# A change to a kernel

A Trainium2 kernel in raw Bass. Each change is traced through the code before it is run; then its result is given, and at the end why.

## The inputs

From the reference program:

~~~python
D_MODEL = 1024
BATCH = 1
SEQ = 1024
DEPTH = 2
GRID_W = 64
CTX_LEN = 256
ATT_HEADS = 8
ATT_KV_HEADS = 2
ATT_HEAD_DIM = 64
ATT_WIDTH = ATT_HEADS * ATT_HEAD_DIM
KV_WIDTH = ATT_KV_HEADS * ATT_HEAD_DIM
WINDOW = 128
BLOCK = 128
ROPE_BASE = 10000.0
M_HEADS = 4
M_HEAD_DIM = 128
M_WIDTH = M_HEADS * M_HEAD_DIM
CONV_K = 5
CHUNK = 128
N_DIR = 2
MIX_WIDTH = ATT_WIDTH + M_WIDTH
EPS = 1e-6
SPLIT_SIZES = (ATT_WIDTH, KV_WIDTH, KV_WIDTH, ATT_WIDTH, M_WIDTH, M_WIDTH, M_WIDTH, M_WIDTH, M_WIDTH, N_DIR * M_HEADS, N_DIR * M_HEADS)
IN_COLS = 2 * ATT_WIDTH + 2 * KV_WIDTH + 5 * M_WIDTH + 2 * N_DIR * M_HEADS
DEPTH_2 = 1
MIX_WIDTH_2 = D_MODEL
N_MIXERS = 4
GROUP_WIDTH = MIX_WIDTH_2 // N_MIXERS
ATT_HEADS_2 = 4
ATT_VDIM = GROUP_WIDTH // ATT_HEADS_2
ATT_QK = ATT_VDIM // 2
Q_BLOCK = 128
CONV_WIDTH = 31
CONV_GROUPS = 4
FNET_GROUPS = 4
SGU_CHUNK = 128
SGU_GROUPS = 4
D_FF = 4 * D_MODEL
A_COLS = 3 * GROUP_WIDTH
B_COLS = 2 * GROUP_WIDTH
C_COLS = GROUP_WIDTH
def setup_inputs(seed=0):
    out = dict(first_inputs(seed))
    for name, value in second_inputs(seed + 1).items():
        if name != "x":
            out[name + "_2"] = value
    return out
def setup_inputs(seed=0):
    import zlib
    import numpy as np
    out = dict(_drawn_inputs(seed))
    spreads = {}
    factors = {'norm_g': 4.315, 'conv_b': 24.695, 'sink': 8.0, 'head_g': 5.747}
    for name, (base, spread) in spreads.items():
        noise = np.random.default_rng([zlib.crc32(name.encode()), seed]).standard_normal(out[name].shape)
        drawn = base * np.exp(spread * noise) if base else spread * noise
        out[name] = __import__('jax').numpy.asarray(drawn.astype(out[name].dtype))
    for name, factor in factors.items():
        out[name] = (out[name] * factor).astype(out[name].dtype)
    return out
~~~

## The kernel

This version passes the check below. Parts that the changes do not touch are left out, as marked.

~~~python
from contextlib import ExitStack
import numpy as np
import concourse.bass as bass
from concourse import mybir
F32 = mybir.dt.float32
BF16 = mybir.dt.bfloat16
F16 = mybir.dt.float16
F32R = mybir.dt.float32r
ACT = mybir.ActivationFunctionType
ALU = mybir.AluOpType
AX_X = mybir.AxisListType.X
P = 128
D_MODEL = 1024
KT = D_MODEL // P
SEQ, CTX = 1024, 256
NX, NC = SEQ // P, CTX // P
NTOK = SEQ + CTX
NTILE = NX + NC
DEPTH = 2
HEADS, KV, DH = 8, 2, 64
MH, MD = 4, 128
MW = MH * MD
# ... lines 23 to 38 left out
SMALL = 3264
# ... lines 40 to 42 left out
        self.sem, self.base, self.n = sem, 0, 0
# ... lines 44 to 49 left out
def host_constants():
# ... lines 51 to 99 left out
    high, low = np.repeat([1, 1, 0, 0], 32), np.repeat([0, 0, 1, 1], 32)
    rows, four = np.arange(P)[:, None, None], np.arange(4)[None, :, None]
# ... lines 102 to 104 left out
    high, low = np.repeat([1, 0, 1, 0], 32), np.repeat([0, 1, 0, 1], 32)
    out["rep"] = np.concatenate([rep_q, np.stack([copy * high, copy * low], 1).astype(f)[:, None]], 1)
    return out
def pairs(eng, n, body):
    for t in range(2):
        body(t, t)
    with eng.Fori(1, n) as i:
        for u in range(2):
            body(2 * i + u, u)
def host_layout(inputs):
    f = np.float32
    def rows(w):
        return w.reshape(w.shape[0] // P, P, w.shape[1]).transpose(1, 0, 2)
# ... lines 118 to 120 left out
    def spread(v):
        return np.broadcast_to(v[None], (P,) + v.shape)
    i = {k: np.asarray(v) for k, v in inputs.items()}
    o = dict(host_constants())
# ... lines 125 to 132 stand in the diff
    for d in range(2):
# ... lines 134 to 140 left out
    for w in i["w_in"]:
        aq, ak, av, az, mq, mk, mv, mo, mz, mi, mf, _ = np.split(w, cut, 1)
# ... lines 143 to 145 left out
        w_ft.append(np.stack([rows(m) for m in [ak] + q + sum([np.split(m, 4, 1) for m in (az, mq, mk)], [])]))
# ... lines 147 to 150 left out
    two = {k[:-2]: v[0] for k, v in i.items() if k.endswith("_2") and k != "final_g_2"}
# ... lines 152 to 168 left out
        at = DH * (g % 2)
# ... lines 170 to 175 left out
def build(nc, A, out):
    with ExitStack() as ctx:
        def sb(name, shape, dt=F32):
            return ctx.enter_context(nc.sbuf_tensor(f"{name}_sb", shape, dt))
        ident = sb("ident", [P, P])
        rot = sb("rot", [P, P])
        small = sb("small", [P, SMALL])
# ... lines 183 to 186 left out
        scc = sb("scc", [P, KT, 2])
        mod = sb("mod", [P, 2, 2 * KT])
        norm_g = sb("norm_g", [P, DEPTH, KT])
        mod_scale = sb("mod_scale", [P, 2, KT])
        pick = small[:, 1024 + 3 * NTILE * 36:][:, 0:2 * P].rearrange("p (v m) -> p v m", v=2)
        gate_rows = small[:, 0:D_MODEL]
# ... lines 193 to 211 left out
        ARENA = 47700
        arena = sb("arena", [P, ARENA])
        arena_at = nc.sbuf_base - 4 * ARENA
        XH, XL, V_TM, TW, TS = 0, 10240, 20480, 22016, 38400
        QT, KR, CST, ROWS, TRIG, ROPE, ACC = 26112, 31232, 33920, 36504, 39064, 41112, 42904
# ... lines 217 to 222 left out
        def part(at, *shape):
            n = int(np.prod(shape))
            assert at + n <= ARENA, (at, shape)
            return shaped(arena[:, at:at + n], shape)
# ... lines 227 to 230 left out
        def apart(name, at, *shape):
            n = int(np.prod(shape))
            assert at + n <= ARENA, (at, shape)
            return shaped(nc.alloc_sbuf_tensor_at(f"{name}_sb", [P, n], F32, offset=arena_at + 4 * at)[:, :], shape)
# ... lines 235 to 250 stand in the diff
        q_t = part(QT, 4, NTILE, P)
# ... lines 252 to 290 left out
        gate, gate_c, final_g = part(ACC, D_MODEL), part(ACC + 1024, D_MODEL), part(ACC + 1024, D_MODEL)
        sq_junk = part(ROWS, D_MODEL)
        sq_last = part(ROWS + 1024, D_MODEL)
        ps = ctx.enter_context(nc.psum_tensor("ps", [P, 8, 512], F32))
# ... lines 295 to 376 left out
        x_dram = [A["xall"]] + [dram(f"x_{l + 1}", [NTILE, P, D_MODEL]) for l in range(DEPTH)]
        def layer_tiles(l):
            return NTILE if l < DEPTH - 1 else NX
        def first_block_layer(l, block, sems):
            def sem(name):
                sems.append(nc.alloc_semaphore(name=f"{name}_{l}"))
                return sems[-1]
# ... lines 384 to 387 left out
            const_ld = sem("const_ld")
            CONSTS = [(ident[:, :], "ident"), (rot[:, :], "rot"), (sel[:, :, :], "sel"), (tri[:, :, :], "tri"),
                      (cc[:, :, :], "cc"), (pick[64:66, :, :], "pick"), (norm_g[:, :, :], "norm_g"),
                      (conv_w[:, :, :, :], "conv_w"), (conv_b[:, :, :], "conv_b"), (gate_b[:, :, :], "gate_b"),
# ... lines 392 to 405 stand in the diff
            pads = sem_per_layer("pads")
# ... lines 407 to 432 left out
            p_w, p_fg = sem_per_layer("p_w"), sem_per_layer("p_fg")
# ... lines 434 to 440 stand in the diff
                    body(b, b, WIN, WIN)
                with eng.Fori(1, NX // 2 - 1) as i:
# ... lines 443 to 448 left out
            def tm_products():
                made = []
# ... lines 451 to 454 left out
            def tm_evacuated(i):
                of = tm_products()
# ... lines 457 to 459 left out
            def mlstm_steps(step, ctx_outputs):
                for j in range(NTILE):
                    tiles = (NX + j, NTILE - 1 - j) if j < NC else (j - NC, NX - 1 - (j - NC))
                    after = None if j == NTILE - 1 else NX + j + 1 if j < NC - 1 else j + 1 - NC
                    step(j, tiles, ctx_outputs or j >= NC, after, ctx_outputs or j >= NC - 1)
            @block.sync
            def _(sp):
# ... lines 467 to 484 stand in the diff
                    def store(i, b, t):
                        evacuated, n = tm_evacuated(i)
                        to, width = targets[b](t)
                        sp.wait_ge(evacuated, n)
# ... lines 489 to 500 stand in the diff
                                sp.dma_start(ft_raw[n % 2], A["w_ft"][l, n - 1]).then_inc(ft_w[l][n % 2], 16)
                        if i >= 3:
                            store(i - 3, *made[i - 3])
                    for i in range(TM_ALL - 3, TM_ALL):
                        store(i, *made[i])
                def ft(l):
                    sp.wait_ge(nt_tr, NTILE)
                    sp.dma_start(cos_t, A["cos"]).then_inc(ft_trig[l], 16)
                    sp.dma_start(sin_t, A["sin"]).then_inc(ft_trig[l], 16)
# ... lines 510 to 531 left out
                def mlstm(l):
# ... lines 533 to 537 left out
                    def step(j, tiles, outputs, next_tile, next_outputs):
# ... lines 539 to 544 left out
                        if j == 1:
                            sp.wait_ge(a_out[l], nt)
                            sp.dma_start(w_out, A["w_out"][l]).then_inc(p_w[l], 16)
                    mlstm_steps(step, nt > NX)
                def output(l):
                    nt = layer_tiles(l)
                    if l == DEPTH - 1:
                        sp.dma_start(final_g, A["final_g"]).then_inc(p_fg[l], 16)
                    sp.wait_ge(m_h[l], 2 * nt)
                    sp.wait_ge(m_del[l], 2 * NTILE)
                    sp.wait_ge(m_w[l], 2 * nt)
# ... lines 556 to 562 stand in the diff
                        sp.dma_start(x_dram[l + 1][t], x_new[u]).then_inc(p_store[l][u], 16)
                    def next_loads(t, u):
                        sp.wait_ge(p_hz[l], t + 1)
# ... lines 566 to 584 stand in the diff
                norm_tm(l)
                ft(l)
                attention(l)
                mlstm(l)
# ... lines 589 to 610 stand in the diff
                                           start=True, stop=True)
                    mm.then_inc(gt_mm, 1)
                def norm_tm(l):
                    def turn(t):
                        u = t % 2
                        pe.wait_ge(nt_xs, t + 1)
                        if t >= 2:
                            pe.wait_ge(nt_ev_act, t - 1)
                            pe.wait_ge(nt_ev_dve, t - 1)
                        for k in range(KT):
                            mm = pe.transpose(ps[:, 2 * u + k // 4, (k % 4) * P:(k % 4 + 1) * P],
                                              xt[t % 3][:, k * P:(k + 1) * P], ident[:, :])
# ... lines 623 to 629 stand in the diff
                            pe.wait_ge(*tm_evacuated(i - 4))
                        for k in range(KT):
                            at, hi, lo = ps[:, 4 + i % 4, 0:TM_WIDTH[b]], xn_hi[:, k, t, :], xn_lo[:, k, t, :]
                            pe.matmul(at, hi, tm_hi[b][:, k, :], start=k == 0, stop=False)
# ... lines 634 to 648 stand in the diff
                        pe.wait_ge(*tm_evacuated(i))
                    pe.wait_ge(nt_ev_act, NTILE)
                    pe.wait_ge(nt_ev_dve, NTILE)
# ... lines 652 to 655 left out
                    def tile(n, ntok):
# ... lines 657 to 660 left out
                        for c, at in enumerate(range(0, ntok, 512)):
                            size = min(512, ntok - at)
                            for k in range(KT):
                                to, hi, lo = ps[:, 3 * u + c, 0:size], ft_hi[u][:, k, :], ft_lo[u][:, k, :]
# ... lines 665 to 836 left out
                def output(l):
                    nt = layer_tiles(l)
                    def turn(t, u):
                        pe.wait_ge(p_hz[l], t + 1)
                        if not isinstance(t, int) or t >= 2:
                            pe.wait_ge(p_ev[l], t - 1)
                        for j in range(MH):
                            mm = pe.transpose(ps[:, 4 + u, j * P:(j + 1) * P], h_z[u][:, j * P:(j + 1) * P], ident[:, :])
                        mm.then_inc(p_tr[l], 1)
# ... lines 846 to 856 left out
                    def product(t, u):
                        pe.wait_ge(p_ev[l], t + 1)
                        pe.wait_ge(p_att[l], t - 1)
                        pe.wait_ge(p_gated[l], t - 1)
                        for c in range(2):
                            for k in range(KT):
# ... lines 863 to 868 stand in the diff
                    pe.wait_ge(m_h[l], 2 * nt)
                    pe.wait_ge(m_c[l], 2 * NTILE)
                    turn(0, 0)
                    turn(1, 1)
# ... lines 873 to 888 stand in the diff
# ... lines 889 to 892 left out
            def _(dve):
                def bcast(col, n):
                    return col.unsqueeze(2).to_broadcast([col.shape[0], col.shape[1], n])
                def setup():
# ... lines 897 to 899 left out
# ... lines 900 to 905 stand in the diff
                    dve.tensor_scalar(stat[:, 1, c:c + 1], stat[:, 0, c:c + 1], 1.0 / D_MODEL, EPS, ALU.mult, ALU.add).then_inc(nt_ms, 1)
                    dve.wait_ge(nt_rs, t + 1)
                    dve.tensor_scalar(xt[t % 3], xt[t % 3], stat[:, 2, c:c + 1], None, ALU.mult).then_inc(nt_xs, 1)
# ... lines 909 to 931 stand in the diff
                    dve.wait_ge(gt_mm, 1)
                    dve.wait_ge(mqk_out[0], 16 * MH)
                    for v in range(n_v):
# ... lines 935 to 952 stand in the diff
                            dve.wait_ge(tm_out[i % 4], 16 * (i // 4))
                        got = ps[:, 4 + i % 4, :]
                        if b == 1:
                            ins = dve.tensor_copy(tm_st[i % 4], got)
                        else:
                            dve.tensor_copy(tm_st[i % 4][:, 0:MD], got[:, 0:MD])
# ... lines 959 to 982 stand in the diff
# ... lines 983 to 987 left out
                def low_ft(n):
                    u = n % 2
                    dve.wait_ge(ft_w_hi, n)
                    dve.tensor_tensor(ft_lo[u], ft_raw[u], ft_hi[u].bitcast(F32), ALU.subtract).then_inc(ft_w_lo, 1)
# ... lines 992 to 1147 left out
                    def rows(g):
                        return slice(g * DH, (g + 1) * DH)
# ... lines 1150 to 1240 left out
                def output(l):
                    nt = layer_tiles(l)
                    def heads_norm(t, u):
# ... lines 1244 to 1253 left out
                    def residual(t, u, gate):
# ... lines 1255 to 1262 left out
                        dve.tensor_tensor(x_new[u], gated, x_in[u], ALU.add).then_inc(p_new[l], 1)
                        if l == DEPTH - 1:
                            dve.wait_ge(f_sq, t + 1)
                            dve.tensor_scalar(stat[:, 1, 4:5], stat[:, 0, 4:5], 1.0 / D_MODEL, EPS, ALU.mult, ALU.add).then_inc(f_ms, 1)
                            dve.wait_ge(f_rs, t + 1)
                            dve.scalar_tensor_tensor(out=x_new[u], in0=x_new[u], scalar=stat[:, 2, 4:5], in1=final_g,
                                                     op0=ALU.mult, op1=ALU.mult).then_inc(f_x, 1)
                    if l == DEPTH - 1:
# ... lines 1271 to 1287 stand in the diff
                mlstm(l)
                output(l)
            @block.scalar
            def _(act):
                def modulation():
                    if l == 0:
                        act.wait_ge(const_ld, CONST_ALL)
                        act.activation(scc[:, :, :], cc[:, :, :], ACT.Silu).then_inc(silu_c, 1)
                def high_tm(b):
                    act.wait_ge(tm_w[b], 16)
                    act.activation(tm_hi[b], tm_raw[b], ACT.Copy).then_inc(tm_w_hi, 1)
                def high_ft(n):
                    u = n % 2
                    act.wait_ge(ft_w[l][u], 16 * ((n + 1) // 2))
                    act.activation(ft_hi[u], ft_raw[u], ACT.Copy).then_inc(ft_w_hi, 1)
                def norm_tm(l):
                    def squares(t):
                        act.wait_ge(nt_ld[t % 3], 16 * (t // 3) + 16)
# ... lines 1306 to 1324 stand in the diff
                            act.wait_ge(tm_out[i % 4], 16 * (i // 4))
                        if b == 0:
                            ins = act.activation(tm_st[i % 4], ps[:, 4 + i % 4, :], ACT.Silu)
# ... lines 1328 to 1348 stand in the diff
                            evacuate(i, b)
# ... lines 1350 to 1631 left out
            def sem(name):
                sems.append(nc.alloc_semaphore(name=f"{name}_{number}"))
                return sems[-1]
# ... lines 1635 to 1666 left out
            xn_hi, xn_lo = sem("xn_hi"), sem("xn_lo")
# ... lines 1668 to 1684 left out
                def load_x(t, u):
                    if not isinstance(t, int) or t >= 2:
                        sp.wait_ge(x_ld[u], 8 * (t - u) if not isinstance(t, int) else 16 * (t // 2))
                    sp.dma_start(x_res[:, t, :], x_dram[DEPTH][t]).then_inc(x_ld[u], 16)
# ... lines 1689 to 1715 left out
                def next_loads(g, u):
                    sp.wait_ge(up_mm, FT * g)
                    load_up(g + 1, 1 - u)
                    sp.wait_ge(dn_mm, 16 * g)
                    load_down(g)
# ... lines 1721 to 1736 left out
                def store(t, u):
                    sp.wait_ge(out_ready, t + 1)
                    sp.dma_start(out[t], out_s[u]).then_inc(out_st[u], 16)
# ... lines 1740 to 2019 left out
                def scale_rows(n, xs, t, u):
                    s = norm_sems[n]
                    mean_square(n, t)
                    dve.wait_ge(s["rs"], t + 1)
                    if not isinstance(t, int) or t >= 2:
                        dve.wait_ge(s["tr"], t - 1)
                    dve.tensor_scalar(xs[u], x_res[:, t, :], stat[:, 2, bass.ds(t, 1)], None, ALU.mult).then_inc(s["xs"], 1)
# ... lines 2027 to 2134 left out
                    def residual(t, u):
                        dve.wait_ge(wo_mm, t + 1)
                        dve.tensor_tensor(x_res[:, t, :], x_res[:, t, :], ps_flat[:, 2048 + 1024 * u:3072 + 1024 * u], ALU.add).then_inc(x_add, 1)
# ... lines 2138 to 2225 left out
                def high(t):
                    s = norm_sems["2"]
                    act.wait_ge(s["ev_act"], t + 1)
                    act.wait_ge(s["ev_dve"], t + 1)
                    for n in range(2):
                        ins = act.activation(xn2_hi[n][:, :, bass.ts(t, P)], xn2_raw[:, 4 * n:4 * n + 4, bass.ts(t, P)], ACT.Copy)
                    ins.then_inc(xn_hi, 1)
# ... lines 2233 to 2296 left out
                    def evacuate(s, h):
                        act.wait_ge(d_t, s + 1)
                        act.activation(w_t[h % 2].rearrange("p n q -> p (n q)"), ps_flat[:, 2048:3072], ACT.Copy).then_inc(d_t_act, 1)
# ... lines 2300 to 2427 left out
                    def low(t):
                        pool.wait_ge(xn_hi, t + 1)
                        for n in range(2):
                            cols = bass.ts(t, P)
                            ins = pool.tensor_tensor(xn2_lo[n][:, :, cols], xn2_raw[:, 4 * n:4 * n + 4, cols], xn2_hi[n][:, :, cols].bitcast(F32),
                                                     ALU.subtract)
                        ins.then_inc(xn_lo, 1)
# ... lines 2435 to 2493 left out
~~~

## The check

Each version is built for the chip and then run in the instruction-level simulator with its race detector on. The run must end, and the outputs must be finite and agree with the reference within bounds. A version can fail by a data race, a semaphore race, a deadlock, NaN or inf, wrong values, a read of memory that it has not written, or a refusal by the build. The simulator fills memory that was never written with NaN and refuses most reads of bytes that still belong to an earlier tile.

## Change 1, to the kernel above

~~~diff
--- before.py
+++ after.py
@@ -125,8 +125,12 @@
     o["wmask"] = (o["wmask"].view(np.uint32) >> 16).astype(np.uint16)
     o["xall"] = np.concatenate([i["x"][0], i["ctx"][0]], 0).reshape(NTILE, P, D_MODEL)
     o["cc"] = np.stack([cols(i["c"][0]), cols(i["c_ctx"])], 2)
-    o["w_ada"] = np.stack([np.stack([rows(w[:, 512 * b:512 * b + 512]) for b in range(6)]) for w in i["w_ada"]])
-    o["b_ada"] = np.broadcast_to(i["b_ada"][None], (2,) + i["b_ada"].shape)
+    o["w_ada"] = i["w_ada"].reshape(DEPTH, KT, P, 3 * D_MODEL)
+    b_ada = np.zeros((DEPTH, P, 2, 512), f)
+    for n in range(6):
+        for v in range(2):
+            b_ada[:, 32 * (n % 4) + v, n // 4] = i["b_ada"][:, 512 * n:512 * (n + 1)]
+    o["b_ada"] = b_ada
     o["norm_g"], o["conv_b"], o["head_g"] = cols(i["norm_g"]), cols(i["conv_b"]), cols(i["head_g"])
     o["conv_w"] = cols(i["conv_w"]).transpose(0, 1, 3, 2)
     gate = np.zeros((36, DEPTH, 2), f)
@@ -235,16 +239,19 @@
         xn_hi, xn_lo = rounded("xn1_hi", XH, KT, NTILE, P), rounded("xn1_lo", XL, KT, NTILE, P)
         xn_hi_flat, xn_lo_flat = [x.rearrange("p k t n -> p k (t n)") for x in (xn_hi, xn_lo)]
         v_tm = part(V_TM, NTILE + 2, P)
-        ada_w = [part(XH + 4096 * u, KT, 512) for u in range(2)]
-        ada_b, mod_rows = arena[0:2, XL:XL + 3 * D_MODEL], arena[0:2, XL + 3 * D_MODEL:XL + 5 * D_MODEL]
+        ada_first = ([part(XL + 2048 * u, 2 * D_MODEL) for u in range(4)], [part(TW + at, D_MODEL) for at in (3072, 7168)],
+                     small[:, 1024:2048].rearrange("p (n m) -> p n m", n=2), part(XL + 9216, 512))
+        ada_late = [part(ROWS + 2048 + 2048 * u, 2 * D_MODEL) for u in range(2)]
+        ada_next = (ada_late, [w[:, 0:D_MODEL] for w in ada_late], part(ACC + 2048, 2, 512), part(ACC + 3072, 512))
         tm_raw = [part(TW + 8192 * (b % 2), KT, n) for b, n in enumerate(TM_WIDTH)]
         tm_lo = [rounded(f"tm_lo{b}", TW + 8192 * (b % 2), KT, n) for b, n in enumerate(TM_WIDTH)]
         tm_hi = [rounded(f"tm_hi{b}", TW + 8192 * (b % 2) + 4096, KT, n) for b, n in enumerate(TM_WIDTH)]
         xt = [part(TS + 1024 * u, D_MODEL) for u in range(3)]
-        xf = [apart(f"xf{u}", TS + 3072 + 1024 * u, KT, P) for u in range(2)]
+        xm = [apart(f"xm{u}", TS + 3072 + 2048 * u, KT, 2 * P) for u in range(2)]
+        x_hat = part(XH, KT, NTILE, P)
         gates_tm = part(TS + 3072, NTILE, 4, 32)
-        junk = part(TS + 5120, D_MODEL)
-        tm_st = [part(TS + 6144 + 512 * u, MW) for u in range(4)]
+        junk = part(V_TM, D_MODEL)
+        tm_st = [part(TS + 7168 + 512 * u, MW) for u in range(4)]
         ft_raw = [part(TW + 2048 * u, KT, P) for u in range(2)]
         ft_lo = [rounded(f"ft_lo{u}", TW + 2048 * u, KT, P) for u in range(2)]
         ft_hi = [rounded(f"ft_hi{u}", TW + 2048 * u + 1024, KT, P) for u in range(2)]
@@ -392,14 +399,17 @@
                       (head_g[:, :, :], "head_g"), (sink[:, :, :], "sink")]
             CONST_ALL = 16 * len(CONSTS)
             setup_dve = sem("setup_dve")
-            ada_ld, ada_use = [sem(f"ada_ld{u}") for u in range(2)], sem("ada_use")
-            silu_c, ada_b_ld, ada_row = sem("silu_c"), sem("ada_b_ld"), sem("ada_row")
-            mod_tr, mod_col, ada_done = sem("mod_tr"), sem("mod_col"), sem("ada_done")
+            silu_c = sem("silu_c")
+            def ada_sems(when, bufs):
+                made = {n: sem(f"ada_{n}_{when}") for n in ("use", "b_ld", "row", "tr", "mod")}
+                return {**made, "ld": [sem(f"ada_ld{u}_{when}") for u in range(bufs)]}
+            ada_own = ada_sems("own", 4) if l == 0 else None
+            ada_after = ada_sems("after", 2) if l < DEPTH - 1 else None
             gt_mm, gt_ev = sem("gt_mm"), sem("gt_ev")
             tm_w, tm_w_hi, tm_w_lo = [sem(f"tm_w{b}") for b in range(4)], sem("tm_w_hi"), sem("tm_w_lo")
             nt_ld = [sem(f"nt_ld{u}") for u in range(3)]
             nt_sq, nt_ms, nt_rs, nt_xs, nt_tr = [sem(n) for n in ("nt_sq", "nt_ms", "nt_rs", "nt_xs", "nt_tr")]
-            nt_ev_act, nt_ev_dve, nt_hi, nt_lo = [sem(n) for n in ("nt_ev_act", "nt_ev_dve", "nt_hi", "nt_lo")]
+            nt_ev_act, nt_ev_dve, nt_mod, nt_hi, nt_lo = [sem(n) for n in ("nt_ev_act", "nt_ev_dve", "nt_mod", "nt_hi", "nt_lo")]
             tm_mm, tm_ev_act, tm_ev_dve = sem("tm_mm"), sem("tm_ev_act"), sem("tm_ev_dve")
             tm_out = [sem(f"tm_out{u}") for u in range(4)]
             gt_zero = sem("gt_zero")
@@ -434,7 +444,7 @@
             p_x, p_o, p_z, p_store = [sem_per_slot(n) for n in ("p_x", "p_o", "p_z", "p_store")]
             p_sig, p_sum, p_hg, p_sq, p_ms, p_rs, p_hn, p_hz, p_tr, p_ev, p_att, p_mm, p_gated, p_new = [sem_per_layer(n) for n in (
                 "p_sig", "p_sum", "p_hg", "p_sq", "p_ms", "p_rs", "p_hn", "p_hz", "p_tr", "p_ev", "p_att", "p_mm", "p_gated", "p_new")]
-            f_sq, f_ms, f_rs, f_x = sem("f_sq"), sem("f_ms"), sem("f_rs"), sem("f_x")
+            f_sq, f_ms, f_rs, f_x = [sem(n) for n in ("f_sq", "f_ms", "f_rs", "f_x")] if l == DEPTH - 1 else 4 * [None]
             def query_blocks(eng, body):
                 nt = layer_tiles(l)
                 for b in range(2):
@@ -467,18 +477,36 @@
                 if l == 0:
                     for view, name in CONSTS:
                         sp.dma_start(view, A[name]).then_inc(const_ld, 16)
+                def load_main(of, s, bufs, k):
+                    n = len(bufs)
+                    if k >= n:
+                        sp.wait_ge(s["use"], k - n + 1)
+                    sp.dma_start(bufs[k % n], A["w_ada"][of, k][:, 0:2 * D_MODEL]).then_inc(s["ld"][k % n], 16)
+                def load_gate(of, s, bufs, k):
+                    sp.wait_ge(s["use"], KT + max(0, k - 1))
+                    sp.dma_start(bufs[k % 2], A["w_ada"][of, k][:, 2 * D_MODEL:]).then_inc(s["ld"][k % 2], 16)
+                def load_x(t):
+                    if t >= 3:
+                        sp.wait_ge(nt_tr, t - 2)
+                    sp.dma_start(xt[t % 3], x_dram[l][t]).then_inc(nt_ld[t % 3], 16)
                 def modulation():
-                    sp.dma_start(ada_b, A["b_ada"][:, l, :]).then_inc(ada_b_ld, 16)
-                    for n in range(6):
-                        if n >= 2:
-                            sp.wait_ge(ada_use, n - 1)
-                        sp.dma_start(ada_w[n % 2], A["w_ada"][l, n]).then_inc(ada_ld[n % 2], 16)
-                        if n == 1:
-                            for u in range(3):
-                                sp.dma_start(xt[u], x_dram[l][u]).then_inc(nt_ld[u], 16)
-                            sp.dma_start(tm_raw[0], A["w_tm0"][l]).then_inc(tm_w[0], 16)
+                    for t in range(3):
+                        load_x(t)
+                    if l == 0:
+                        sp.dma_start(ada_first[2], A["b_ada"][l]).then_inc(ada_own["b_ld"], 16)
+                        for k in range(4):
+                            load_main(l, ada_own, ada_first[0], k)
+                    sp.dma_start(tm_raw[0], A["w_tm0"][l]).then_inc(tm_w[0], 16)
+                    if l == 0:
+                        for k in range(4, KT):
+                            load_main(l, ada_own, ada_first[0], k)
+                            load_x(k - 1)
                 def norm_tm(l):
+                    if l == 0:
+                        load_x(7)
                     sp.dma_start(tm_raw[1], A["w_tm1"][l]).then_inc(tm_w[1], 16)
+                    for t in range(8 if l == 0 else 3, NTILE):
+                        load_x(t)
                     targets = (lambda t: (z_dram[l][t], MW), lambda t: (o_dram[l][t], MW),
                                lambda t: (mv_dram[l][t, :, 0:3, :].rearrange("p h d -> p (h d)"), 3 * MD),
                                lambda t: (mv_dram[l][t, :, 3, :], MD))
@@ -489,12 +517,11 @@
                         sp.dma_start(to, tm_st[i % 4][:, 0:width]).then_inc(tm_out[i % 4], 16)
                     made = tm_products()
                     for i, (b, t) in enumerate(made):
-                        if b == 0 and t + 3 < NTILE:
-                            sp.wait_ge(nt_tr, t + 1)
-                            sp.dma_start(xt[t % 3], x_dram[l][t + 3]).then_inc(nt_ld[t % 3], 16)
                         if t == 0 and b in (1, 2):
                             sp.wait_ge(tm_mm, i)
                             sp.dma_start(tm_raw[b + 1], A[f"w_tm{b + 1}"][l]).then_inc(tm_w[b + 1], 16)
+                        if l == 0 and b == 1 and t < KT:
+                            load_gate(l, ada_own, ada_first[1], t)
                         if t == 0 and b == 3:
                             sp.wait_ge(tm_mm, i)
                             for n in (1, 2):
@@ -556,7 +583,7 @@
                     def load(t, u):
                         sp.dma_start(o_in[u], o_dram[l][t]).then_inc(p_o[l][u], 16)
                         sp.dma_start(z_in[u], z_dram[l][t]).then_inc(p_z[l][u], 16)
-                    def load_x(t, u):
+                    def load_in(t, u):
                         sp.dma_start(x_in[u], x_dram[l][t]).then_inc(p_x[l][u], 16)
                     def store(t, u):
                         sp.wait_ge(p_new[l], t + 1) if l == 0 else sp.wait_ge(f_x, t + 1)
@@ -566,19 +593,32 @@
                         load(t + 2, u)
                     for t in range(2):
                         load(t, t)
-                        load_x(t, t)
+                        load_in(t, t)
+                    if l < DEPTH - 1:
+                        sp.dma_start(ada_next[2], A["b_ada"][l + 1]).then_inc(ada_after["b_ld"], 16)
+                        for k in range(2):
+                            load_main(l + 1, ada_after, ada_next[0], k)
                     next_loads(0, 0)
-                    with sp.Fori(0, NX // 2 - 2) as i:
-                        for u in range(2):
-                            next_loads(2 * i + u + 1, 1 - u)
-                            store(2 * i + u, u)
-                            load_x(2 * i + u + 2, u)
+                    for t in range(NX - 4):
+                        next_loads(t + 1, 1 - t % 2)
+                        if l < DEPTH - 1:
+                            if t < 3:
+                                load_main(l + 1, ada_after, ada_next[0], 2 * t + 2)
+                                load_main(l + 1, ada_after, ada_next[0], 2 * t + 3)
+                            else:
+                                for k in range(2):
+                                    load_gate(l + 1, ada_after, ada_next[1], k)
+                        store(t, t % 2)
+                        load_in(t + 2, t % 2)
                     for t in range(NX - 4, nt):
                         if t + 3 < nt:
                             next_loads(t + 1, (t + 1) % 2)
                         store(t, t % 2)
                         if t + 2 < nt:
-                            load_x(t + 2, t % 2)
+                            load_in(t + 2, t % 2)
+                        if l < DEPTH - 1 and t < NX - 1:
+                            for k in (2 * (t - 3), 2 * (t - 3) + 1):
+                                load_gate(l + 1, ada_after, ada_next[1], k)
                     for u in range(2):
                         sp.wait_ge(p_store[l][u], 16 * (nt // 2))
                 modulation()
@@ -589,22 +629,28 @@
                 output(l)
             @block.tensor
             def _(pe):
-                def modulation():
-                    if l == 0:
-                        pe.wait_ge(silu_c, 1)
-                        pe.wait_ge(const_ld, CONST_ALL)
-                    for n in range(6):
-                        pe.wait_ge(ada_ld[n % 2], 16 * (n // 2 + 1))
-                        for k in range(KT):
-                            mm = pe.matmul(ps[0:2, n, :], scc[:, k, :], ada_w[n % 2][:, k, :], start=k == 0, stop=k == KT - 1)
-                        mm.then_inc(ada_use, 1)
-                    pe.wait_ge(ada_row, 4)
-                    for f in range(2 * KT):
-                        mm = pe.transpose(ps[:, 6, 2 * f:2 * f + 2], mod_rows[:, f * P:(f + 1) * P], ident[0:2, 0:2])
-                    mm.then_inc(mod_tr, 1)
+                def ada_main(s, bufs, k, bank):
+                    n = len(bufs)
+                    pe.wait_ge(s["ld"][k % n], 16 * (k // n) + 16)
+                    for j in range(4):
+                        mm = pe.matmul(ps[32 * j:32 * j + 2, bank, :], scc[:, k, :], bufs[k % n][:, 512 * j:512 * (j + 1)],
+                                       start=k == 0, stop=k == KT - 1)
+                    mm.then_inc(s["use"], 1)
+                def ada_gate(s, bufs, k, bank):
+                    pe.wait_ge(s["ld"][k % 2], 16 * (KT // len(s["ld"])) + 16 * (k // 2) + 16)
+                    for j in range(2):
+                        mm = pe.matmul(ps[32 * j:32 * j + 2, bank, :], scc[:, k, :], bufs[k % 2][:, 512 * j:512 * (j + 1)],
+                                       start=k == 0, stop=k == KT - 1)
+                    mm.then_inc(s["use"], 1)
+                def ada_turn(s, rows, bank):
+                    pe.wait_ge(s["row"], 5)
+                    for f in range(4):
+                        mm = pe.transpose(ps[:, bank, f * P:(f + 1) * P], rows[:, f * P:(f + 1) * P], ident[:, :])
+                    mm.then_inc(s["tr"], 1)
                 def spread_gates(l):
                     pe.wait_ge(ft_ev[l], F_TILES)
-                    pe.wait_ge(ada_row, 6)
+                    if l == 0:
+                        pe.wait_ge(ada_own["row"], 7)
                     for v in range(2 if l < DEPTH - 1 else 1):
                         for n in range(2):
                             mm = pe.matmul(ps[:, 4 + 2 * v + n, :], pick[64:66, v, :], gate_rows[64:66, 512 * n:512 * (n + 1)],
@@ -623,7 +669,7 @@
                         mm.then_inc(nt_tr, 1)
                     def product(i, b, t):
                         if b == 0:
-                            pe.wait_ge(nt_lo, t + 1)
+                            pe.wait_ge(nt_lo, t // 2 + 1)
                         if t == 0:
                             pe.wait_ge(tm_w_lo, b + 1)
                         if i >= 4:
@@ -634,15 +680,32 @@
                             pe.matmul(at, hi, tm_lo[b][:, k, :], start=False, stop=False)
                             mm = pe.matmul(at, lo, tm_hi[b][:, k, :], start=False, stop=k == KT - 1)
                         mm.then_inc(tm_mm, 1)
-                    pe.wait_ge(ada_done, 1)
-                    turn(0)
-                    turn(1)
+                    if l == 0:
+                        pe.wait_ge(const_ld, CONST_ALL)
+                        turn(0)
+                        turn(1)
+                        pe.wait_ge(silu_c, 1)
+                        ada_main(ada_own, ada_first[0], 0, 6)
+                        turn(2)
+                        for k in range(1, 5):
+                            ada_main(ada_own, ada_first[0], k, 6)
+                        for k in range(5, KT):
+                            turn(k - 2)
+                            ada_main(ada_own, ada_first[0], k, 6)
+                        ada_turn(ada_own, ada_first[3], 7)
+                        turned_x = 6
+                    else:
+                        for t in range(3):
+                            turn(t)
+                        turned_x = 3
                     for i, (b, t) in enumerate(tm_products()):
-                        if b == 0 and t + 2 < NTILE:
-                            turn(t + 2)
+                        if b == 0 and t + turned_x < NTILE:
+                            turn(t + turned_x)
                         if b == 1 and t == 0:
-                            pe.wait_ge(nt_lo, NTILE)
+                            pe.wait_ge(nt_lo, NTILE // 2)
                         product(i, b, t)
+                        if l == 0 and b == 1 and 1 <= t <= KT:
+                            ada_gate(ada_own, ada_first[1], t - 1, 0)
                 def ft(l):
                     nt = layer_tiles(l)
                     for i in range(TM_ALL - 4, TM_ALL):
@@ -863,6 +926,16 @@
                                 mm = pe.matmul(ps[:, 2 * u + c, :], mix_st[u][:, k, :], w_out[:, k, 512 * c:512 * (c + 1)],
                                                start=k == 0, stop=k == KT - 1)
                         mm.then_inc(p_mm[l], 1)
+                    def modulation(t):
+                        if l < DEPTH - 1:
+                            if t < 4:
+                                for k in (2 * t, 2 * t + 1):
+                                    ada_main(ada_after, ada_next[0], k, 6)
+                            elif t < 8:
+                                if t == 4:
+                                    ada_turn(ada_after, ada_next[3], 7)
+                                for k in (2 * t - 8, 2 * t - 7):
+                                    ada_gate(ada_after, ada_next[1], k, 6)
                     pe.wait_ge(p_w[l], 16)
                     for t in range(2):
                         first_half(t, t)
@@ -873,16 +946,12 @@
                     second_half(0, 0)
                     second_half(1, 1)
                     turn(2, 0)
-                    last = NX // 2 if nt > NX else NX // 2 - 1
-                    with pe.Fori(1, last) as i:
-                        turn(2 * i + 1, 1)
-                        product(2 * i, 0)
-                        turn(2 * i + 2, 0)
-                        product(2 * i + 1, 1)
-                    turn(nt - 1, 1)
-                    product(nt - 2, 0)
-                    product(nt - 1, 1)
-                modulation()
+                    modulation(0)
+                    for t in range(2, nt):
+                        if t + 1 < nt:
+                            turn(t + 1, (t + 1) % 2)
+                        product(t, t % 2)
+                        modulation(t - 1)
                 norm_tm(l)
                 ft(l)
                 spread_gates(l)
@@ -900,6 +969,29 @@
                     dve.wait_ge(const_ld, CONST_ALL)
                     dve.tensor_copy(ident_bf[:, :], ident[:, :]).then_inc(setup_dve, 1)
                     dve.tensor_scalar(neg_sink[:, :, :], sink[:, :, :], -1.0, None, ALU.mult).then_inc(setup_dve, 1)
+                def rows_of(s, of, rows, bias, bank):
+                    dve.memset(rows, 0.0).then_inc(s["row"], 1)
+                    dve.wait_ge(s["row"], 1)
+                    dve.wait_ge(s["b_ld"], 16)
+                    dve.wait_ge(s["use"], KT)
+                    for j in range(4):
+                        at = slice(32 * j, 32 * j + 2)
+                        dve.tensor_tensor(rows[at, :], ps[at, bank, :], bias[at, 0, :], ALU.add).then_inc(s["row"], 1)
+                def columns_of(s, of, bank):
+                    dve.wait_ge(s["tr"], 1)
+                    if of == 0:
+                        dve.wait_ge(const_ld, CONST_ALL)
+                    got = ps[:, bank, :].rearrange("p (f j v) -> p v j f", f=4, j=4)
+                    dve.tensor_copy(mod[:, :, :].rearrange("p v (j f) -> p v j f", j=4), got[:, 0:2]).then_inc(s["mod"], 1)
+                    dve.wait_ge(s["mod"], 1)
+                    dve.scalar_tensor_tensor(out=mod_scale[:, :, :], in0=mod[:, :, KT:2 * KT], scalar=1.0,
+                                             in1=norm_g[:, of, :].unsqueeze(1).to_broadcast([P, 2, KT]), op0=ALU.add, op1=ALU.mult).then_inc(s["mod"], 1)
+                def gate_rows_of(s, bias, bank):
+                    dve.wait_ge(s["use"], 2 * KT)
+                    for j in range(2):
+                        at = slice(32 * j, 32 * j + 2)
+                        dve.tensor_tensor(gate_rows[64:66, 512 * j:512 * (j + 1)], ps[at, bank, :], bias[at, 1, :], ALU.add)\
+                            .then_inc(s["row"], 1)
                 def scale_rows(t):
                     c = t % 8
                     dve.wait_ge(nt_sq, t + 1)
@@ -909,23 +1001,6 @@
                 def low_tm(b):
                     dve.wait_ge(tm_w_hi, b + 1)
                     dve.tensor_tensor(tm_lo[b], tm_raw[b], tm_hi[b].bitcast(F32), ALU.subtract).then_inc(tm_w_lo, 1)
-                def modulation():
-                    for t in range(3):
-                        scale_rows(t)
-                    low_tm(0)
-                    dve.wait_ge(ada_b_ld, 16)
-                    for n in range(6):
-                        dve.wait_ge(ada_use, n + 1)
-                        to = mod_rows[:, 512 * n:512 * (n + 1)] if n < 4 else gate_rows[64:66, 512 * (n - 4):512 * (n - 3)]
-                        dve.tensor_tensor(to, ps[0:2, n, :], ada_b[:, 512 * n:512 * (n + 1)], ALU.add).then_inc(ada_row, 1)
-                    dve.wait_ge(mod_tr, 1)
-                    if l == 0:
-                        dve.wait_ge(const_ld, CONST_ALL)
-                    got = ps[:, 6, 0:4 * KT].rearrange("p (k v) -> p v k", v=2)
-                    dve.tensor_copy(mod[:, :, :], got).then_inc(mod_col, 1)
-                    dve.wait_ge(mod_col, 1)
-                    dve.scalar_tensor_tensor(out=mod_scale[:, :, :], in0=mod[:, :, KT:2 * KT], scalar=1.0,
-                                             in1=norm_g[:, l, :].unsqueeze(1).to_broadcast([P, 2, KT]), op0=ALU.add, op1=ALU.mult).then_inc(ada_done, 1)
                 def spread_gates(l):
                     n_v = 2 if l < DEPTH - 1 else 1
                     dve.wait_ge(ft_mm[l], F_TILES)
@@ -935,18 +1010,23 @@
                         ins = dve.tensor_copy((gate, gate_c)[v], ps_flat[:, 2048 + 1024 * v:3072 + 1024 * v])
                     ins.then_inc(gt_ev, 1)
                 def norm_tm(l):
-                    def modulate(t):
-                        u, v = t % 2, int(t >= NX)
+                    def keep(t):
                         dve.wait_ge(nt_tr, t + 1)
-                        if t >= 2:
-                            dve.wait_ge(nt_lo, t - 1)
-                        for k in range(4, KT):
-                            ins = dve.tensor_scalar(xf[u][:, k, :], ps[:, 2 * u + 1, (k - 4) * P:(k - 3) * P],
+                        dve.tensor_copy(x_hat[:, 4:8, t, :], ps[:, 2 * (t % 2) + 1, :].rearrange("p (k n) -> p k n", k=4)).then_inc(nt_ev_dve, 1)
+                    def modulate(p):
+                        v = int(2 * p >= NX)
+                        dve.wait_ge(nt_ev_act, 2 * p + 2)
+                        dve.wait_ge(nt_ev_dve, 2 * p + 2)
+                        if p >= 2:
+                            dve.wait_ge(nt_lo, p - 1)
+                        for k in range(KT):
+                            ins = dve.tensor_scalar(xm[p % 2][:, k, :].rearrange("p (t n) -> p t n", t=2), x_hat[:, k, 2 * p:2 * p + 2, :],
                                                     mod_scale[:, v, k:k + 1], mod[:, v, k:k + 1], ALU.mult, ALU.add)
-                        ins.then_inc(nt_ev_dve, 1)
-                    def low(t):
-                        dve.wait_ge(nt_hi, t + 1)
-                        dve.tensor_tensor(xn_lo[:, :, t, :], xf[t % 2], xn_hi[:, :, t, :].bitcast(F32), ALU.subtract).then_inc(nt_lo, 1)
+                        ins.then_inc(nt_mod, 1)
+                    def low(p):
+                        dve.wait_ge(nt_hi, p + 1)
+                        dve.tensor_tensor(xn_lo[:, :, 2 * p:2 * p + 2, :].rearrange("p k t n -> p k (t n)"), xm[p % 2],
+                                          xn_hi[:, :, 2 * p:2 * p + 2, :].rearrange("p k t n -> p k (t n)").bitcast(F32), ALU.subtract).then_inc(nt_lo, 1)
                     def evacuate(i, b, t):
                         dve.wait_ge(tm_mm, i + 1)
                         if i >= 4:
@@ -959,24 +1039,60 @@
                             dve.tensor_copy(v_tm[:, t + 1 if t < NX else t + 2, :], got[:, MD:MD + P])
                             ins = dve.tensor_copy(gates_tm[:, t, :, 0:MH], got[:, MD + P:MD + P + 4 * MH].rearrange("p (n h) -> p n h", n=4))
                         ins.then_inc(tm_ev_dve, 1)
+                    if l == 0:
+                        for t in range(3):
+                            scale_rows(t)
+                        for t in range(3):
+                            keep(t)
+                        for t in range(3, 6):
+                            scale_rows(t)
+                            keep(t)
+                        low_tm(0)
+                        rows_of(ada_own, 0, ada_first[3], ada_first[2], 6)
+                        columns_of(ada_own, 0, 7)
+                        dve.wait_ge(ada_own["mod"], 2)
+                        modulate(0)
+                        scale_rows(6)
+                        low(0)
+                        keep(6)
+                        scale_rows(7)
+                        modulate(1)
+                        low(1)
+                        for t in range(7, NTILE):
+                            keep(t)
+                            if t + 1 < NTILE:
+                                scale_rows(t + 1)
+                            if t < 9:
+                                modulate(t - 5)
+                                low(t - 5)
+                        modulate(4)
+                        low(4)
+                        low_tm(1)
+                    else:
+                        scale_rows(0)
+                        scale_rows(1)
+                        for t in range(NTILE):
+                            if t + 2 < NTILE:
+                                scale_rows(t + 2)
+                            keep(t)
+                            if t == 0:
+                                low_tm(0)
+                            if t % 2:
+                                modulate(t // 2)
+                                low(t // 2)
+                            if t == 6:
+                                low_tm(1)
+                    dve.wait_ge(nt_lo, NTILE // 2)
                     dve.memset(v_tm[:, 0, :], 0.0)
                     dve.memset(v_tm[:, NX + 1, :], 0.0).then_inc(pads[l], 1)
-                    modulate(0)
-                    for t in range(NTILE):
-                        if t + 1 < NTILE:
-                            modulate(t + 1)
-                        low(t)
-                        if t + 3 < NTILE:
-                            scale_rows(t + 3)
-                        if t == 5:
-                            low_tm(1)
-                    dve.wait_ge(nt_lo, NTILE)
                     dve.memset(gates_tm, 0.0).then_inc(gt_zero, 1)
                     for i, (b, t) in enumerate(tm_products()):
                         if b == 1:
                             evacuate(i, b, t)
                             if t == 4:
                                 low_tm(2)
+                            if l == 0 and t == 9:
+                                gate_rows_of(ada_own, ada_first[2], 0)
                         if b == 2 and t == 4:
                             low_tm(3)
                         if b == 3:
@@ -1271,17 +1387,18 @@
                         dve.wait_ge(p_fg[l], 16)
                     for t in range(3):
                         heads_norm(t, t % 2)
-                    def tile(t, u):
-                        heads_norm(t + 3, 1 - u)
-                        residual(t, u, gate)
-                    pairs(dve, NX // 2 - 2, tile)
-                    for t in range(NX - 4, nt):
+                    for t in range(nt):
                         if t + 3 < nt:
                             heads_norm(t + 3, (t + 3) % 2)
+                        if l < DEPTH - 1 and t == 4:
+                            rows_of(ada_after, l + 1, ada_next[3], ada_next[2], 6)
+                        if l < DEPTH - 1 and t == 5:
+                            columns_of(ada_after, l + 1, 7)
                         residual(t, t % 2, gate if t < NX else gate_c)
+                    if l < DEPTH - 1:
+                        gate_rows_of(ada_after, ada_next[2], 6)
                 if l == 0:
                     setup()
-                modulation()
                 norm_tm(l)
                 ft(l)
                 attention(l)
@@ -1306,19 +1423,12 @@
                         if t > 0:
                             act.wait_ge(nt_sq, t)
                         act.activation(junk, xt[t % 3], ACT.Square, accum_out=stat[:, 0, t % 8:t % 8 + 1]).then_inc(nt_sq, 1)
-                    def modulate(t):
-                        u, v = t % 2, int(t >= NX)
+                    def keep(t):
                         act.wait_ge(nt_tr, t + 1)
-                        if t >= 2:
-                            act.wait_ge(nt_lo, t - 1)
-                        for k in range(4):
-                            ins = act.activation(xf[u][:, k, :], ps[:, 2 * u, k * P:(k + 1) * P], ACT.Identity,
-                                                 bias=mod[:, v, k:k + 1], scale=mod_scale[:, v, k:k + 1])
-                        ins.then_inc(nt_ev_act, 1)
-                    def high(t):
-                        act.wait_ge(nt_ev_act, t + 1)
-                        act.wait_ge(nt_ev_dve, t + 1)
-                        act.activation(xn_hi[:, :, t, :], xf[t % 2], ACT.Copy).then_inc(nt_hi, 1)
+                        act.activation(x_hat[:, 0:4, t, :], ps[:, 2 * (t % 2), :].rearrange("p (k n) -> p k n", k=4), ACT.Copy).then_inc(nt_ev_act, 1)
+                    def high(p):
+                        act.wait_ge(nt_mod, p + 1)
+                        act.activation(xn_hi[:, :, 2 * p:2 * p + 2, :].rearrange("p k t n -> p k (t n)"), xm[p % 2], ACT.Copy).then_inc(nt_hi, 1)
                     def evacuate(i, b):
                         act.wait_ge(tm_mm, i + 1)
                         if i >= 4:
@@ -1328,21 +1438,46 @@
                         else:
                             ins = act.activation(tm_st[i % 4][:, 0:3 * MD], ps[:, 4 + i % 4, 0:3 * MD], ACT.Copy)
                         ins.then_inc(tm_ev_act, 1)
+                    nt = layer_tiles(l)
                     for t in range(3):
                         squares(t)
-                    high_tm(0)
-                    act.wait_ge(ada_done, 1)
-                    nt = layer_tiles(l)
-                    for t in range(NTILE + 2):
-                        if t < NTILE:
-                            modulate(t)
-                            high(t)
+                    if l == 0:
+                        for t in range(3):
+                            keep(t)
+                        for t in range(3, 6):
+                            squares(t)
+                            keep(t)
+                        high_tm(0)
+                        for t in range(6, 9):
+                            squares(t)
+                        high(0)
+                        keep(6)
+                        squares(9)
+                        high(1)
+                        for t in range(7, NTILE):
+                            keep(t)
+                            evacuate(t - 7, 0)
+                            if t < 9:
+                                high(t - 5)
+                        high(4)
+                        high_tm(1)
+                        for t in range(3, nt):
+                            evacuate(t, 0)
+                    else:
+                        for t in range(NTILE):
+                            keep(t)
                             if t + 3 < NTILE:
                                 squares(t + 3)
-                            if t == 4:
+                            if t == 0:
+                                high_tm(0)
+                            if t % 2:
+                                high(t // 2)
+                            if t == 5:
                                 high_tm(1)
-                        if 2 <= t < nt + 2:
-                            evacuate(t - 2, 0)
+                            if t >= 4:
+                                evacuate(t - 4, 0)
+                        for t in range(NTILE - 4, nt):
+                            evacuate(t, 0)
                     high_tm(2)
                     for i, (b, t) in enumerate(tm_products()):
                         if b == 2:
~~~

### Trace

1. Hunks in order.
- Host: `w_ada` becomes [2, 8, 128, 3072]; `b_ada` becomes [2, 128, 2, 512], with rows at 32·(n%4)+v.
- Arena: `ada_first` at XL, TW gaps, small 1024:2048 and XL+9216. `ada_next` at ROWS+2048 and ACC+2048. `xm`, `x_hat`, `junk`, `tm_st` placed anew.
- Semaphores: `ada_own`, `ada_after`, `nt_mod` added; `f_*` only in the last layer.
- sync: `load_main`, `load_gate`, `load_x`; the store loop and output loop reworked.
- tensor: `ada_main`, `ada_gate`, `ada_turn`; banks 6, 7 and 0; output loop unrolled.
- vector: `rows_of`, `columns_of`, `gate_rows_of`, `keep`, pairwise `modulate` and `low`.
- scalar: `keep`, pairwise `high`, evacuations moved.

2. Do the arena parts overlap while live? Mains occupy 10240..18432 and rows 19456..19968, all inside `xn_lo`. The first writer of `xn_lo` is `low(0)`, behind `dve.wait_ge(ada_own["mod"], 2)`. That follows `tr` ≥ 1, which follows PE's last read of the rows and `use` = 8. Closed.

3. Gate buffers are 25088..26112 and 29184..30208, inside the b=0 weights (22016..30208). `load_gate(…, 0)` comes after `sp.wait_ge(tm_mm, i)` at b=1, t=0, so every b=0 product is finished. `tm_raw[2]` and `tm_lo[2]` take 8·384 = 3072 words from 22016 and end at 25088; `tm_hi[2]` ends at 29184. These are exact neighbours without overlap.

4. `xm` spans 41472..45568 and `tm_st` 45568..47616, below ARENA 47700. `gates_tm` overlaps `xm[0]`, but its memset follows `dve.wait_ge(nt_lo, NTILE // 2)`, which implies `high(4)` and `low(4)`. `junk` in V_TM is last written by `squares(9)`; `nt_lo` = 5 needs `nt_hi` = 5, later on the ScalarE queue. Both memsets are ordered.

5. `x_hat` aliases `xn_hi` with the same [8, 10, 128] layout. `high(p)` overwrites tiles 2p and 2p+1 after `nt_mod` ≥ p+1, when `modulate(p)` has read them. `xm[p%2]` is rewritten after `nt_lo` ≥ p-1, so `low(p-2)` is done. Same-engine reads are covered too: `modulate` waits on `nt_ev_dve`, needed because the Trainium skill's VectorE page says the drain does not make read-after-write safe.

6. Is the accumulation sound? `ada_main` opens four groups in bank 6 at partitions 0, 32, 64, 96. The Trainium skill's PSUM page says `first_mm` clears bank × written quadrants, so k=0 starts do not clear each other. `rows_of` waits `use` ≥ 8; memset plus four adds gives row = 5, matching `ada_turn`. The full memset makes all 128 rows defined.

7. Columns: transposing chunk f puts row 32j+v at column 128f+32j+v. The rearrange `(f j v) -> v j f` then fills mod index 4j+f, which is feature (512j+128f)/128. Host bias index n//4 gives 0 for the four mains and 1 for gates on partitions 0 and 32. Values agree.

8. Bank 7 is also product 3's and bank 6 product 2's. Product 0 waits `nt_lo` ≥ 1, which needs `mod` = 2, hence both reads are finished. Gates use bank 0 from b=1, t=1; `nt_lo` ≥ 5 implies `nt_ev_act` ≥ 10, so turn 8's contents are evacuated. `gate_rows_of` precedes the b=3 evacuations for which `ft` waits.

9. Layer 0 deadlock trace. SP: mains 0..3 free; main 4 needs use 1; x3 needs tr 1; main 7 needs use 4; x6 needs tr 4. PE gives turn 0, 1, main 0, turn 2, mains 1..4, turn 3. Main 4 needs only use 1, and x3 only tr 1, so turn 3 arrives. x7 needs tr 5, x8 tr 6 (turn 5); `squares(8)` can finish before `high(0)`. Turn 6 needs xs 7, which DVE gives after `modulate(0)`. `squares(9)` needs x9, at tr 7, and turn 6 supplies it.

10. Later trips: `low(2)` needs `high(2)`, behind `evacuate(0)`, which needs product 0 (`nt_lo` 1). `high(3)` is behind `evacuate(1)`; `high(4)` behind `evacuate(2)`, where product 2 needs `nt_lo` 2. All reached. Product 4 needs evacuation 0 and `nt_lo` 3. Evacuations 0..2 then 3..9 cover ten.

11. Layer 1: keeps 0..9, evacuations 0..5, then 6 and 7. At t=6 `keep` needs turn 6, after product 2, whose `nt_lo` 2 comes from DVE t=3. At t=9 turn 9 follows product 5, with `nt_lo` 3 from t=5. Evacuation 4 needs store 0, issued after x9's tr 7 (turn 6, before product 3). No cycle.

12. DMA counts: the own gate wait starts at 32+16 with four semaphores, the later one at 64+16 with two. Each reuse waits on PE's use of the earlier load, so no two loads share a semaphore in flight. `load_gate` k=7 waits 14. Spread waits row 7 = 1+4+2.

13. Output of layer 0. Mains 2t, 2t+1 run in `modulation(t)` after product t+1. SP issues mains 2,3 at t=0; 4,5 at t=1; 6,7 at t=2 (use 5, 6). Gate 0 at t=3 needs use 8, after product 4, which needs `p_gated` 3. DVE `rows_of` at t=4 needs use 8, and residual 3 has run. `columns_of` at t=5 needs tr after product 5 (`p_gated` 4). SP at t=4 waits use 10, from gates 0 and 1, which need nothing from load 8. `modulation(7)` brings use to 16 for `gate_rows_of`. Progress holds.

14. Output memory: ada_late is 38552..42648, clear of `sq_last` ending at 38552; bias 44952 and rows 45976..46488 are past `gate_c`. Other output buffers, mlstm's users of these bytes and banks 6/7, and the halves' banks are in omitted lines, as is the rest of `small`. Printed waits on `m_h`, `m_del`, `m_w` and `m_c` precede the first accesses.

15. Legality: PSUM plus SBUF inputs share start quadrants; GpSimd gains no PSUM operand; outputs in PSUM are fp32. Semaphores grow by about five in layer 0; the total cannot be formed. The last layer's `f_sq` users shown are under `l == DEPTH - 1`.

16. Weighing: no printed line shows a fault. The riskiest access is the gate loads into leftovers of the b=0 weights, closed by `sp.wait_ge(tm_mm, i)`; next is layer 1's modulation during output, whose unseen neighbours leave some doubt. The forecast is a pass.

Verdict before the run: it passes the check (chance of passing: 77 in 100).

### Result

The version passed the check. It also gave the right result on a Trainium2 chip.

## Why change 1 passed

A near version failed with a data race:

~~~text
PsumBankConflict: PSUM bank conflict (core 0): PE WRITE(ps) and the earlier PE WRITE(ps) both use PSUM bank 7, partitions 0-31, and nothing orders them: the earlier instruction is PE instruction #84 and engine PE is only synchronized with PE instructions through #80. PSUM collision: two Tensor Engine matmuls from different row tiles (stationary operands at SBUF partitions 0 and 32, tiling mode 32x128) write the same PSUM bank quadrant (partitions 0-127 and 0-127) without ordering. The PE array runs different row tiles of one tiling mode concurrently; on trn2 this is NRT error 1004 (PSUM_COLLISION) at 4 or more fp32 columns per matmul and silently wrong sums at 1-2 columns.
[cut]
~~~

From that version to this one (the hunks that bear on the fault; 3 others are left out):

~~~diff
--- before.py
+++ after.py
@@ -644,13 +644,12 @@
                     mm.then_inc(s["use"], 1)
                 def ada_turn(s, rows, bank):
-                    pe.wait_ge(s["row"], 4)
-                    for f in range(2 * KT):
-                        at = slice(32 * (f // 4), 32 * (f // 4) + 2)
-                        mm = pe.transpose(ps[:, bank, 2 * f:2 * f + 2], rows[at, (f % 4) * P:(f % 4 + 1) * P], ident[at, at])
+                    pe.wait_ge(s["row"], 5)
+                    for f in range(4):
+                        mm = pe.transpose(ps[:, bank, f * P:(f + 1) * P], rows[:, f * P:(f + 1) * P], ident[:, :])
                     mm.then_inc(s["tr"], 1)
                 def spread_gates(l):
                     pe.wait_ge(ft_ev[l], F_TILES)
                     if l == 0:
-                        pe.wait_ge(ada_own["row"], 6)
+                        pe.wait_ge(ada_own["row"], 7)
                     for v in range(2 if l < DEPTH - 1 else 1):
                         for n in range(2):
@@ -972,4 +971,6 @@
                     dve.tensor_scalar(neg_sink[:, :, :], sink[:, :, :], -1.0, None, ALU.mult).then_inc(setup_dve, 1)
                 def rows_of(s, of, rows, bias, bank):
+                    dve.memset(rows, 0.0).then_inc(s["row"], 1)
+                    dve.wait_ge(s["row"], 1)
                     dve.wait_ge(s["b_ld"], 16)
                     dve.wait_ge(s["use"], KT)
@@ -981,6 +982,6 @@
                     if of == 0:
                         dve.wait_ge(const_ld, CONST_ALL)
-                    got = ps[:, bank, 0:4 * KT].rearrange("p (k v) -> p v k", v=2)
-                    dve.tensor_copy(mod[:, :, :], got).then_inc(s["mod"], 1)
+                    got = ps[:, bank, :].rearrange("p (f j v) -> p v j f", f=4, j=4)
+                    dve.tensor_copy(mod[:, :, :].rearrange("p v (j f) -> p v j f", j=4), got[:, 0:2]).then_inc(s["mod"], 1)
                     dve.wait_ge(s["mod"], 1)
                     dve.scalar_tensor_tensor(out=mod_scale[:, :, :], in0=mod[:, :, KT:2 * KT], scalar=1.0,
~~~

The weak place is the turning of modulation rows into columns in PSUM bank 7. Now `pe.transpose(ps[:, bank, f * P:(f + 1) * P], rows[:, f * P:(f + 1) * P], ident[:, :])` reads all 128 partitions four times, so each of these four writes to the bank comes from one full-height row tile. `dve.memset(rows, 0.0)` and `pe.wait_ge(s["row"], 5)` (one memset, four adds) make the unused rows finite. `"p (f j v) -> p v j f"` then picks v = 0 and 1 of each 32 columns.

The near version read `rows[at, ...]` with `at` starting at 0, 32, 64 or 96, and wrote all sixteen results into one bank with no ordering. The message names stationary operands at partitions 0 and 32, tiling mode 32x128, and bank 7; the pair is likely the last transpose of one four-transpose group and one of the next. The deciding rule is in the message and in the Trainium skill's PSUM page: different row tiles may not write one bank at the same time.

The four `ada_main` groups in bank 6 differ only in column tile, since `scc[:, k, :]` and the weights span all partitions. The bias of `ada_first` lies in `small`, outside the arena. In `xn_lo`, for example in the free words at `XL + 8192`, `low` would overwrite it before `gate_rows_of` reads it.

The trace in hindsight. The forecast was right. Steps 6 and 7 decide most: they recount row = 5, the memset of all rows and the column map 4j+f. They treat the memset only as a matter of defined data, and never ask which row tiles write bank 7, which is the hazard that the near version met. Step 6 tests column quadrants for `ada_main` alone, and step 8 only tests bank 7 against product 3. Steps 14 and 15 left the omitted output buffers, the rest of `small` and the semaphore total open; the pass settles these for the checker, and the right result on the chip supports it.

To carry over. When a change adds transposes or matmuls that read operands at partition offsets 0, 32, 64 or 96, check that no two of different row tiles of one tiling mode write the same PSUM bank and quadrant unordered; if the operand is widened to all partitions instead, check that the unused rows are written first.
